# A change to a kernel

A Trainium2 kernel in Tile for eight cores. Each change is traced through the code before it is run; then its result is given, and at the end why.

## The inputs

From the reference program:

~~~python
D_MODEL = 2048
BATCH = 1
SEQ = 512
DEPTH = 1
EPS = 1e-6
MLA_HEADS = 8
QK_NOPE_DIM = 128
QK_ROPE_DIM = 64
V_HEAD_DIM = 128
QK_HEAD_DIM = QK_NOPE_DIM + QK_ROPE_DIM
Q_LORA_RANK = 512
KV_LORA_RANK = 512
MLA_WIDTH = MLA_HEADS * V_HEAD_DIM
CONV_GROUPS = 8
CONV_GROUP_DIM = 128
CONV_WIDTH = CONV_GROUPS * CONV_GROUP_DIM
MIX_WIDTH = MLA_WIDTH + CONV_WIDTH
CONV_KERNEL = 3
ROPE_THETA = 10000.0
Q_BLOCK = 128
IN_SPLITS = (Q_LORA_RANK, KV_LORA_RANK, QK_ROPE_DIM, CONV_WIDTH, CONV_WIDTH, CONV_WIDTH)
IN_WIDTH = sum(IN_SPLITS)
D_FF = 5632
kernel_name = "hymba_mla_shortconv_convffn_encoder_block"
_first_inputs = setup_float32
_narrow_inputs = setup_float32
~~~

The reference program's inputs, by name, type and shape, before any split over the cores:

~~~text
x: bfloat16 [1, 512, 2048]
attn_norm_g: bfloat16 [1, 2048]
w_in: bfloat16 [1, 2048, 4160]
q_a_norm_g: bfloat16 [1, 512]
kv_a_norm_g: bfloat16 [1, 512]
w_q_b: bfloat16 [1, 512, 1536]
w_kv_b: bfloat16 [1, 512, 2048]
sc_conv_w: bfloat16 [1, 3, 1024]
out_norm_attn_g: bfloat16 [1, 1024]
out_norm_conv_g: bfloat16 [1, 1024]
w_o: bfloat16 [1, 2048, 2048]
ffn_norm_g: bfloat16 [1, 2048]
w_ffn_up: bfloat16 [1, 2048, 11264]
ffn_conv_w: bfloat16 [1, 3, 11264]
ffn_conv_b: bfloat16 [1, 11264]
w_ffn_down: bfloat16 [1, 5632, 2048]
final_norm_g: bfloat16 [2048]
~~~

## The kernel

This version passes the check below.

~~~python
import math
import ml_dtypes
import numpy as np
from concourse import bass, mybir
BF = mybir.dt.bfloat16
F32 = mybir.dt.float32
HF = mybir.dt.float16
ACTF = mybir.ActivationFunctionType
OP = mybir.AluOpType
AX = mybir.AxisListType
PE = mybir.EngineType.PE
SP = mybir.EngineType.SP
EPS = 1e-6
S8 = ("core_a", "core_b", "hbm")
GROUPS = [list(range(8))]
NT = 4
def input_shard_spec():
    return {
        "x": (None, S8, None),
        "w_q_b": (None, None, S8),
        "w_kv_b": (None, None, S8),
        "sc_conv_w": (None, None, S8),
        "out_norm_attn_g": (None, S8),
        "out_norm_conv_g": (None, S8),
        "w_o": (None, None, S8),
        "ffn_norm_g": (None, S8),
        "w_ffn_down": (None, None, S8),
        "final_norm_g": (S8,),
    }
def _tables():
    pos = np.arange(512, dtype=np.float32)
    inv = (1.0 / (10000.0 ** (np.arange(0, 64, 2, dtype=np.float32) / 64))).astype(np.float32)
    ang = pos[None, :] * inv[:, None]
    cos, sin = np.cos(ang), np.sin(ang)
    rope = np.concatenate([cos, cos, -sin, sin], axis=0)
    eye = np.eye(128, dtype=np.float32)
    dup = np.zeros((128, 128), np.float32)
    for k in range(128):
        dup[k, k % 64] = 1.0
        dup[k, k % 64 + 64] = 1.0
    return np.concatenate([eye, dup], axis=1).astype(ml_dtypes.bfloat16), rope.astype(np.float16)
def kernel(tc, ins, outs):
    nc = tc.nc
    out = outs[0]
    V, A, G, T = nc.vector, nc.scalar, nc.gpsimd, nc.tensor
    x = ins["x"]
    w_in = ins["w_in"]
    def dep(later, earlier):
        tc.add_manual_dep(
            later.ins,
            earlier.ins.name,
            mybir.DependencyInfo(mybir.DependencyClass.Sync, mybir.DependencyReason.DATA),
            reason="load order",
        )
    from contextlib import ExitStack
    with ExitStack() as es:
        cp = es.enter_context(tc.sbuf_pool(name="cp", bufs=1))
        ps = es.enter_context(tc.psum_pool(name="ps", bufs=1))
        es.enter_context(tc.manual_schedule(engines={PE, SP, mybir.EngineType.Activation, mybir.EngineType.DVE, mybir.EngineType.Pool}))
        def acc(name, dt=F32, n=512):
            return ps.tile([128, n], dt, name=name, tag="acc", bufs=6)
        def small(name, shape, dt=F32):
            return ps.tile(shape, dt, name=name, tag="small", bufs=2)
        tabb = cp.tile([128, 256], BF, name="tabb")
        eye = tabb[:, 0:128]
        dup = tabb[:, 128:256]
        ropet = cp.tile([128, 512], HF, name="ropet")
        rope = ropet[:]
        onesb = cp.tile([128, 128], BF, name="onesb")
        mhalf = cp.tile([128, 8], F32, name="mhalf")
        garow = cp.tile([16, 128], BF, name="garow", tag="garow")
        lrow = cp.tile([8, 128], BF, name="lrow")
        urow = cp.tile([8, 704], BF, name="urow")
        ga = cp.tile([128, 16], F32, name="ga")
        vec = cp.tile([128, 7], F32, name="vec")
        lvec = cp.tile([128, 8], F32, name="lvec")
        uvec = cp.tile([128, 48], F32, name="uvec")
        wo = cp.tile([128, 16, 256], BF, name="wo")
        UC = (256, 448)
        ug = [cp.tile([128, 16, c], BF, name=f"ug{i}") for i, c in enumerate(UC)]
        uv = [cp.tile([128, 16, c], BF, name=f"uv{i}") for i, c in enumerate(UC)]
        wd = cp.tile([128, 5, 8, 256], BF, name="wd")
        wdh = cp.tile([128, 4, 256], BF, name="wdh")
        gfin = cp.tile([128, 256], BF, name="gfin")
        r3 = [cp.tile([128, 8, 2, 260], BF, name=f"r3{h}") for h in range(2)]
        x2 = cp.tile([128, NT, 256], F32, name="x2")
        r2b = cp.tile([128, 512], F32, name="r2b")
        p1 = tc.sbuf_pool(name="p1", bufs=1)
        q1 = p1.__enter__()
        xT = [q1.tile([128, 8, 256], BF, name=f"xT{i}") for i in range(4)]
        rC = q1.tile([128, 8, 66], BF, name="rC")
        xra = q1.tile([64, 8, 256], BF, name="xra")
        xr = q1.tile([128, NT, 256], BF, name="xr")
        xo2 = q1.tile([64, 2048], BF, name="xo2")
        wg = [q1.tile([128, 16, 128], BF, name=f"wg{i}") for i in range(2)]
        wq = q1.tile([128, 4, 256], BF, name="wq")
        wkv = q1.tile([128, 4, 256], BF, name="wkv")
        payx = [q1.tile([128, 256], BF, name=f"payx{i}") for i in range(4)]
        payc = q1.tile([128, 66], BF, name="payc")
        pay1 = q1.tile([128, 512], HF, name="pay1")
        r1 = q1.tile([128, 8, 512], HF, name="r1")
        pays = q1.tile([128, 16], BF, name="pays")
        rs = q1.tile([128, 8, 16], BF, name="rs")
        payk = q1.tile([128, 64], HF, name="payk")
        rk = q1.tile([128, 8, 64], HF, name="rk")
        payy = [q1.tile([128, 264], BF, name=f"payy{h}") for h in range(2)]
        ry = [q1.tile([128, 8, 264], BF, name=f"ry{h}") for h in range(2)]
        payo = [q1.tile([128, 264], BF, name=f"payo{h}") for h in range(2)]
        ro = [q1.tile([128, 8, 264], BF, name=f"ro{h}") for h in range(2)]
        pay3 = [q1.tile([128, 260], BF, name=f"pay3{t}") for t in range(NT)]
        rx2 = q1.tile([128, 512], F32, name="rx2")
        rx4 = q1.tile([128, NT], F32, name="rx4")
        rx4s = q1.tile([128, NT], F32, name="rx4s")
        gcol = q1.tile([128, 1], F32, name="gcol")
        ropeo = q1.tile([128, 64], F32, name="ropeo")
        roperx = q1.tile([128, 64], F32, name="roperx")
        csq = q1.tile([128, 512], BF, name="csq", tag="csq")
        qa_ = q1
        xo = qa_.tile([128, 1024], BF, name="xo", tag="xo")
        wc = qa_.tile([128, 16, 128], BF, name="wc", tag="wc")
        wkr = qa_.tile([128, 16, 128], BF, name="wkr", tag="wkr")
        sqj = qa_.tile([128, 1024], BF, name="sqj", tag="sqj")
        tab_np, rope_np = _tables()
        tab_d = nc.inline_tensor(tab_np, name="tabs")
        rope_d = nc.inline_tensor(rope_np, name="ropes")
        spid = nc.sync.partition_id()
        A.dma_start(out=xo[:], in_=x[0].rearrange("t (h c) -> h t c", h=2))
        A.dma_start(out=tabb[:], in_=tab_d[:, :])
        A.dma_start(out=garow[:], in_=ins["attn_norm_g"][0].rearrange("(k p) -> k p", p=128))
        gpid = nc.gpsimd.partition_id()
        def win(off, k0=0, k1=16):
            return w_in[0, k0 * 128:k1 * 128, bass.ds(spid * 128 + off, 128)].rearrange("(k p) c -> p k c", p=128)
        nc.sync.dma_start(out=wc[:], in_=win(0))
        A.dma_start(out=lrow[0:4, :], in_=ins["q_a_norm_g"][0].rearrange("(k p) -> k p", p=128))
        A.dma_start(out=lrow[4:8, :], in_=ins["kv_a_norm_g"][0].rearrange("(k p) -> k p", p=128))
        cw = ins["ffn_conv_w"][0].rearrange("t (h c) -> h t c", h=2)
        cb = ins["ffn_conv_b"][0].rearrange("(h c) -> h c", h=2)
        for h in range(2):
            nc.sync.dma_start(out=urow[3 * h:3 * h + 3, :], in_=cw[h, :, bass.ds(spid * 704, 704)])
        nc.sync.dma_start(out=urow[6:8, :], in_=cb[:, bass.ds(spid * 704, 704)])
        V.memset(onesb[:], 1.0)
        V.memset(mhalf[:], -0.5)
        shared = xT + [rC, r1, rs, rk, ry[0], ry[1], ro[0], ro[1], r3[0], r3[1], xra]
        cc = es.enter_context(ExitStack())
        c1 = cc.enter_context(tc.collective(replica_groups=GROUPS, shared_outs=[b[:] for b in shared], sems=19))
        def hilo(dst, src, n, eps=0.0):
            V.tensor_scalar(dst[:, 0:n], src, eps, None, OP.add)
            return V.scalar_tensor_tensor(dst[:, n:2 * n], src, eps, dst[:, 0:n], OP.add, OP.subtract)
        def words(pay, c0, n, senders):
            w = pay[:, c0:c0 + 4 * n].bitcast(F32)
            V.memset(w[:, n:2 * n], EPS / senders)
            return w[:, 0:n]
        wy = [words(payy[h], 256, 2, 8) for h in range(2)]
        wo_ = [words(payo[h], 256, 2, 8) for h in range(2)]
        ws = words(pays, 0, 4, 4)
        w3 = [words(pay3[t], 256, 1, 8) for t in range(NT)]
        def sumr(dst, rcv, n):
            V.tensor_reduce(dst, rcv.bitcast(F32).rearrange("p r (s t) -> p t r s", s=2), AX.XY, OP.add)
        def bcast(coll, i, dst, src, pat):
            dst, src = dst[:], src[:]
            if src.dtype == BF:
                dst, src = dst.bitcast(F32), src.bitcast(F32)
            inc = coll.remote_dma_broadcast_einops(dst, src, remote_sem=coll.sems[i], repeat=pat)
            coll.wait_inc(coll.sems[i], inc, acquire=[dst])
            return coll.last_trigger
        P2 = "R p f -> S p R f"
        def rsqrt(dst, src):
            G.tensor_tensor(dst, src, mhalf[0:src.shape[0], 0:src.shape[-1]], OP.pow)
        def bc(name, r, dst, pool):
            hl = pool.tile([128, 2 * NT], BF, name=f"hl_{name}")
            hilo(hl[:], r, NT)
            for t in range(NT):
                for s in range(2):
                    T.matmul(dst[:, t * 128:(t + 1) * 128], hl[:, s * NT + t:s * NT + t + 1].to_broadcast([128, 128]), eye,
                             start=(s == 0), stop=(s == 1))
        def warm(n):
            pw = small("pw", [128, 256])
            for i in range(n):
                T.matmul(pw[:], onesb[:], onesb[:].unsqueeze(1).to_broadcast([128, 2, 128]), start=True, stop=True,
                         skip_group_check=True)
        warm(13)
        pg = small("pg", [128, 16], BF)
        T.transpose(pg[:], garow[:], eye[0:16, 0:16])
        V.tensor_copy(ga[:], pg[:])
        for i in range(4):
            pt = acc(f"pt{i}", BF, 256)
            for b in range(2):
                kk = i * 2 + b
                T.transpose(pt[:, b * 128:(b + 1) * 128], xo[:, kk * 128:(kk + 1) * 128], eye)
            V.tensor_tensor(
                payx[i][:].rearrange("p (b h t) -> p b h t", h=2, b=2),
                pt[:].rearrange("p (b h t) -> p b h t", b=2, h=2),
                ga[:].rearrange("p (h b) -> p b h", h=2)[:, i * 2:i * 2 + 2, :].unsqueeze(3).to_broadcast([128, 2, 2, 64]),
                OP.mult,
            )
            if i < 3:
                bcast(c1, (10, 11, 13)[i], xT[i], payx[i], P2)
            else:
                for b in range(2):
                    bs = slice(b * 128, b * 128 + 128)
                    bcast(c1, (14, 18)[b], xT[i][:, :, bs], payx[i][:, bs], P2)
        vrow = cp.tile([7, 128], BF, name="vrow", tag="garow")
        nc.sync.dma_start(out=vrow[0:1, :], in_=ins["out_norm_attn_g"][:, :])
        nc.sync.dma_start(out=vrow[1:2, :], in_=ins["out_norm_conv_g"][:, :])
        nc.sync.dma_start(out=vrow[2:4, :], in_=ins["ffn_norm_g"][0].rearrange("(k p) -> k p", p=128))
        nc.sync.dma_start(out=vrow[4:7, :], in_=ins["sc_conv_w"][0])
        warm(10)
        def xk(k):
            h, b = divmod(k, 8)
            c0 = (b % 2 * 2 + h) * 64
            return xT[b // 2][:, :, c0:c0 + 64]
        KORD = [0, 1, 8, 9, 2, 3, 10, 11, 4, 5, 12, 13, 6, 14, 7, 15]
        pc = [acc(f"pc{h}", F32, 256) for h in range(2)]
        def c_mm(n, h):
            k = KORD[n]
            T.matmul(pc[h][:], wc[:, k, :], xk(k)[:, 4 * h:4 * h + 4, :], start=(n == 0), stop=(n == 15))
        ssx = q1.tile([128, 1], F32, name="ssx")
        A.activation(sqj[:], xo[:], ACTF.Square, scale=2048 ** -0.5, accum_out=ssx[:])
        sxh = q1.tile([128, 2], BF, name="sxh")
        hilo(sxh[:], ssx[:], 1, EPS / 2)
        pss = small("pss", [128, 1])
        for s in range(2):
            T.matmul(pss[:], dup, sxh[:, s:s + 1], start=(s == 0), stop=(s == 1))
        warm(4)
        mse = q1.tile([128, 1], F32, name="mse")
        V.tensor_copy(mse[:], pss[:])
        rxo = q1.tile([128, 1], F32, name="rxo")
        rsqrt(rxo[:], mse[:])
        V.tensor_copy(payc[:, 64:65], rxo[:])
        V.tensor_copy(payc[:, 65:66], rxo[:])
        for n in range(4):
            for h in range(2):
                c_mm(n, h)
        prx = small("prx", [128, 64])
        T.matmul(prx[:], payc[0:64, 64:65].to_broadcast([64, 128]), eye[0:64, 0:64], start=True, stop=True)
        lastx = V.tensor_copy(payc[:, 0:64], prx[:])
        bcast(c1, 0, rC, payc, P2)
        d = nc.sync.dma_start(out=wkv[:], in_=ins["w_kv_b"][0].rearrange("(k p) c -> p k c", p=128))
        dep(d, lastx)
        nc.sync.dma_start(out=ropet[:], in_=rope_d[:, :])
        rxb = rC[:, :, 0:64]
        pl = small("pl", [128, 8], BF)
        T.transpose(pl[:], lrow[:], eye[0:8, 0:8])
        V.tensor_copy(lvec[:], pl[:])
        G.tensor_copy(gcol[:], lvec[:, bass.ds(gpid, 1)])
        goa, goc, gf = vec[:, 0:1], vec[:, 1:2], vec[:, 2:4]
        scw = vec[:, 4:7]
        for hh in range(2):
            V.tensor_copy(rx4[64 * hh:64 * hh + 64, :], rC[64 * hh:64 * hh + 64, hh:8:2, 64])
        V.tensor_tensor(rx4s[:], rx4[:], rx4[:], OP.mult)
        for n in range(4, 14):
            for h in range(2):
                c_mm(n, h)
        for h in range(2):
            for n in range(14, 16):
                c_mm(n, h)
        for h in range(2):
            hs = slice(256 * h, 256 * h + 256)
            lastc = V.scalar_tensor_tensor(
                pay1[:, hs].rearrange("p (r t) -> p r t", r=4), pc[h][:].rearrange("p (r t) -> p r t", r=4), gcol[:],
                rxb[:, 4 * h:4 * h + 4, :], OP.mult, OP.mult)
            bcast(c1, (1, 15)[h], r1[:, :, hs], pay1[:, hs], P2)
            A.activation(csq[:, hs], pc[h][:], ACTF.Square)
        d = nc.sync.dma_start(out=wkr[:, :, 0:64], in_=w_in[0, :, 1024:1088].rearrange("(k p) c -> p k c", p=128))
        dep(d, lastc)
        pcs = small("pcs", [128, NT])
        for t in range(NT):
            T.matmul(pcs[:, t:t + 1], csq[:, t * 128:(t + 1) * 128], onesb[:, 0:1], start=True, stop=True)
        lasts = V.scalar_tensor_tensor(ws, pcs[:], 1.0 / 512, rx4s[:], OP.mult, OP.mult)
        bcast(c1, 2, rs, pays, P2)
        d = nc.sync.dma_start(out=wq[:, :, 0:192], in_=ins["w_q_b"][0].rearrange("(k p) c -> p k c", p=128))
        dep(d, lasts)
        nc.sync.dma_start(out=xo2[:], in_=x[0, :, :])
        nc.sync.dma_start(out=wg[0][:, 0:8, :], in_=win(1088 + 1024, 0, 8))
        pv = small("pv", [128, 7], BF)
        T.transpose(pv[:], vrow[:], eye[0:7, 0:7])
        V.tensor_copy(vec[:], pv[:])
        pz = {}
        def conv_mm(i, n0=0, n1=16):
            if i not in pz:
                pz[i] = acc(f"pz{i}")
            for n in range(n0, n1):
                k = n
                T.matmul(pz[i][:], wg[i][:, k, :], xk(k), start=(n == 0), stop=(n == 15))
        qb = q1
        qn = qb.tile([128, 512], HF, name="qn", tag="qn")
        qa = qb.tile([128, 512], HF, name="qa")
        kn = qb.tile([128, 512], HF, name="kn")
        vv = qb.tile([128, NT, 128], BF, name="vv")
        ssq = qb.tile([128, 2, NT], F32, name="ssq")
        ssq8 = ssq[:].rearrange("p a b -> p (a b)")
        rqk = qb.tile([128, 2, NT], F32, name="rqk")
        rqs = qb.tile([128, NT], F32, name="rqs")
        rkv = rqk[:, 1, :]
        pkn = acc("pkn")
        pvv = acc("pvv")
        for h in range(2):
            hs = slice(256 * h, 256 * h + 256)
            for k in range(4):
                T.matmul(pkn[:, hs], wkv[:, k, 0:128], r1[:, 4 + k, hs], start=(k == 0), stop=(k == 3))
            for t in (2 * h, 2 * h + 1):
                for k in range(4):
                    T.matmul(pvv[:, t * 128:(t + 1) * 128], r1[:, 4 + k, t * 128:(t + 1) * 128], wkv[:, k, 128:256],
                             start=(k == 0), stop=(k == 3))
        G.tensor_copy(ropeo[:], ropet[:, bass.ds(gpid * 64, 64)])
        V.tensor_tensor(roperx[:], ropeo[:], payc[:, 0:64], OP.mult)
        def q_stat(i):
            sumr(ssq[:, i, :], rs[:, 4 * i:4 * i + 4, :], NT)
            rsqrt(rqk[:, i, :], ssq[:, i, :])
        q_stat(1)
        V.tensor_copy(wkr[:, :, 64:96], wkr[:, :, 32:64])
        V.tensor_copy(wkr[:, :, 96:128], wkr[:, :, 0:32])
        pk = small("pk", [128, 64])
        for k in range(16):
            h, b = divmod(k, 8)
            c0 = (b % 2 * 2 + h) * 64
            T.matmul(pk[:], wkr[:, k, :], payx[b // 2][:, c0:c0 + 64], start=(k == 0), stop=(k == 15))
        prkv = acc("prkv")
        bc("rkv", rkv, prkv, qb)
        kro = q1.tile([128, 64], HF, name="kro")
        V.tensor_tensor(kro[:], pk[:], roperx[:], OP.mult)
        pk2 = small("pk2", [128, 64])
        T.matmul(pk2[:], dup, kro[:], start=True, stop=True)
        lastk = V.tensor_copy(payk[:], pk2[:])
        bcast(c1, 3, rk, payk, P2)
        q_stat(0)
        rkvb = qb.tile([128, 512], F32, name="rkvb", tag="rkvb")
        A.copy(rkvb[:], prkv[:])
        pqn = acc("pqn")
        for k in range(4):
            T.matmul(pqn[:], wq[:, k, 0:128], r1[:, k, :], start=(k == 0), stop=(k == 3))
        A.copy(qn[:], pqn[:])
        V.tensor_copy(wq[:, :, 192:224], wq[:, :, 160:192])
        V.tensor_copy(wq[:, :, 224:256], wq[:, :, 128:160])
        V.tensor_tensor(kn[:], pkn[:], rkvb[:], OP.mult)
        pqa = acc("pqa")
        for k in range(4):
            T.matmul(pqa[:], wq[:, k, 128:256], r1[:, k, :], start=(k == 0), stop=(k == 3))
        V.tensor_scalar(rqs[:], rqk[:, 0, :], 1.0 / math.sqrt(192.0), None, OP.mult)
        for h in range(2):
            hs = slice(256 * h, 256 * h + 256)
            V.tensor_tensor(qa[:, hs], pqa[:, hs], rope[:, hs], OP.mult)
        for t in range(NT):
            A.activation(vv[:, t, :], pvv[:, t * 128:(t + 1) * 128], ACTF.Copy, scale=rkv[:, t:t + 1])
        G.tensor_tensor(rx2[:].rearrange("p (r t) -> p r t", r=8), rxb, rxb, OP.mult)
        inc = c1.remote_dma_broadcast_einops(xra[:], xo2[:], remote_sem=c1.sems[12], rearrange="R p (S c) -> S p R c")
        c1.wait_inc(c1.sems[12], inc, acquire=[xra[:]])
        w_up = ins["w_ffn_up"]
        def wup(base, c0, n):
            return w_up[0, :, bass.ds(spid * 704 + base + c0, n)].rearrange("(k p) c -> p k c", p=128)
        d = nc.sync.dma_start(out=wg[0][:, 8:16, :], in_=win(1088 + 1024, 8, 16))
        dep(d, lastk)
        nc.sync.dma_start(out=wg[1][:], in_=win(1088 + 2048))
        wg.append(q1.tile([128, 16, 128], BF, name="wg2", tag="wc"))
        nc.sync.dma_start(out=wg[2][:], in_=win(1088))
        nc.sync.dma_start(out=wo[:], in_=ins["w_o"][0].rearrange("(k p) c -> p k c", p=128))
        nc.sync.dma_start(out=ug[0][:], in_=wup(0, 0, 256))
        mx = qb.tile([128, NT], F32, name="mx")
        nb = qb.tile([128, NT], F32, name="nb")
        sm = qb.tile([128, NT], F32, name="sm")
        ri = qb.tile([128, NT], F32, name="ri")
        pr = [qb.tile([128, 512], BF, name=f"pr{t}") for t in range(NT)]
        pT = qb.tile([128, NT, 512], BF, name="pT", tag="wkr")
        def soft_a(t):
            ss = acc(f"ss{t}")
            c = slice(t * 128, (t + 1) * 128)
            T.matmul(ss[:], qn[:, c], kn[:], start=True, stop=False)
            T.matmul(ss[:], qa[:, c], rk[:].rearrange("p r c -> p (r c)"), start=False, stop=True)
            V.tensor_reduce(mx[:, t:t + 1], ss[:], AX.X, OP.max)
            V.scalar_tensor_tensor(nb[:, t:t + 1], mx[:, t:t + 1], -1.0, rqs[:, t:t + 1], OP.mult, OP.mult)
            A.activation(pr[t][:], ss[:], ACTF.Exp, bias=nb[:, t:t + 1], scale=rqs[:, t:t + 1],
                         accum_out=sm[:, t:t + 1])
        def soft_b(t):
            V.reciprocal(ri[:, t:t + 1], sm[:, t:t + 1])
            V.tensor_scalar(pr[t][:], pr[t][:], ri[:, t:t + 1], None, OP.mult)
        conv_mm(0, 0, 3)
        soft_a(0)
        soft_a(1)
        soft_b(0)
        soft_a(2)
        soft_b(1)
        soft_a(3)
        soft_b(2)
        soft_b(3)
        zs0 = qb.tile([128, 512], F32, name="zs0", tag="rkvb")
        tp = qb.tile([128, 514], BF, name="tp")
        cu = qb.tile([128, 512], F32, name="cu")
        osq = qb.tile([128, 512], BF, name="osq")
        def pv_t(t):
            pp = acc("pp", BF, 512)
            for k in range(NT):
                T.transpose(pp[:, k * 128:(k + 1) * 128], pr[t][:, k * 128:(k + 1) * 128], eye)
            A.copy(pT[:, :, t * 128:(t + 1) * 128], pp[:].rearrange("p (k c) -> p k c", k=NT))
        def pv_a(h):
            po = acc("po", F32, 256)
            hs = slice(h * 256, (h + 1) * 256)
            for k in range(NT):
                T.matmul(po[:], vv[:, k, :], pT[:, k, hs], start=(k == 0), stop=(k == NT - 1))
            A.activation(osq[:, hs], po[:], ACTF.Square, scale=1024 ** -0.5)
            V.tensor_scalar(payo[h][:, 0:256], po[:], goa, None, OP.mult)
        def pv_b(h):
            pos = small("pos", [128, 2])
            for j in range(2):
                t = 2 * h + j
                T.matmul(pos[:, j:j + 1], osq[:, t * 128:(t + 1) * 128], onesb[:, 0:1], start=True, stop=True)
            last = V.tensor_copy(wo_[h], pos[:])
            bcast(c1, 4 + h, ro[h], payo[h], P2)
            return last
        conv_mm(0, 3, 16)
        V.tensor_tensor(zs0[:], pz[0][:], rx2[:], OP.mult)
        pv_t(0)
        pv_t(1)
        conv_mm(1, 0, 4)
        pv_a(0)
        pv_t(2)
        pv_t(3)
        conv_mm(1, 4, 8)
        lasto = pv_b(0)
        pv_a(1)
        conv_mm(1, 8, 12)
        pv_b(1)
        conv_mm(1, 12, 16)
        V.memset(tp[:, 0:1], 0.0)
        V.memset(tp[:, 513:514], 0.0)
        V.tensor_tensor(tp[:, 1:513], pz[1][:], zs0[:], OP.mult)
        for h in range(2):
            c0 = 256 * h
            A.mul(cu[:, c0:c0 + 256], tp[:, 1 + c0:257 + c0], scw[:, 1:2])
        def conv_cu(h):
            c0 = 256 * h
            cuh = cu[:, c0:c0 + 256]
            V.scalar_tensor_tensor(cuh, tp[:, c0:c0 + 256], scw[:, 0:1], cuh, OP.mult, OP.add)
            V.scalar_tensor_tensor(cuh, tp[:, 2 + c0:258 + c0], scw[:, 2:3], cuh, OP.mult, OP.add)
        conv_cu(0)
        pz2 = [acc(f"pz2{h}", F32, 256) for h in range(2)]
        def gate_b(h, n0=0, n1=16):
            for n in range(n0, n1):
                k = n
                T.matmul(pz2[h][:], wg[2][:, k, :], xk(k)[:, 4 * h:4 * h + 4, :], start=(n == 0), stop=(n == 15))
        gate_b(0)
        for hh in range(2):
            G.tensor_copy(xr[64 * hh:64 * hh + 64, :, :], xra[:, hh:8:2, :])
        yv = qb.tile([128, 512], BF, name="yv", tag="csq")
        ysq = qb.tile([128, 512], BF, name="ysq", tag="qn")
        def y_a(h):
            hs = slice(h * 256, (h + 1) * 256)
            V.tensor_tensor(yv[:, hs], pz2[h][:], cu[:, hs], OP.mult)
            A.activation(ysq[:, hs], yv[:, hs], ACTF.Square, scale=1024 ** -0.5)
            V.tensor_scalar(payy[h][:, 0:256], yv[:, hs], goc, None, OP.mult)
        def y_b(h):
            pys = small("pys", [128, 2])
            for j in range(2):
                t = 2 * h + j
                T.matmul(pys[:, j:j + 1], ysq[:, t * 128:(t + 1) * 128], onesb[:, 0:1], start=True, stop=True)
            last = V.tensor_tensor(wy[h], pys[:], rx4s[:, 2 * h:2 * h + 2], OP.mult)
            bcast(c1, 6 + h, ry[h], payy[h], P2)
            return last
        ra = qb.tile([128, NT], F32, name="ra")
        rc = qb.tile([128, NT], F32, name="rc")
        def stat(dst, sums_ap, tag):
            nn = sums_ap.shape[2] // 4
            tmp = qb.tile([128, nn], F32, name=f"st_{tag}")
            sumr(tmp[:], sums_ap, nn)
            rsqrt(dst, tmp[:])
        xc = qb.tile([128, NT, 256], F32, name="xc")
        x2h = qb.tile([128, NT, 256], BF, name="x2h", tag="sqj")
        pat, pcv = {}, {}
        def attn_stat(h):
            stat(ra[:, 2 * h:2 * h + 2], ro[h][:, :, 256:264], f"ra{h}")
        def conv_stat(h):
            stat(rc[:, 2 * h:2 * h + 2], ry[h][:, :, 256:264], f"rc{h}")
        def conv_stat_b(h):
            V.tensor_tensor(rc[:, 2 * h:2 * h + 2], rc[:, 2 * h:2 * h + 2], rx4[:, 2 * h:2 * h + 2], OP.mult)
        def attn_mm(t):
            h, j = divmod(t, 2)
            pat[t] = acc(f"pat{t}", F32, 256)
            for k in range(8):
                T.matmul(pat[t][:], ro[h][:, k, j * 128:(j + 1) * 128], wo[:, k, :], start=(k == 0), stop=(k == 7))
        def attn_ev(t):
            V.scalar_tensor_tensor(xc[:, t, :], pat[t][:], ra[:, t:t + 1], xr[:, t, :], OP.mult, OP.add)
        def conv_mm2(t):
            h, j = divmod(t, 2)
            pcv[t] = acc(f"pcv{t}", F32, 256)
            for k in range(8):
                T.matmul(pcv[t][:], ry[h][:, k, j * 128:(j + 1) * 128], wo[:, 8 + k, :], start=(k == 0), stop=(k == 7))
        def conv_ev2(t):
            V.scalar_tensor_tensor(x2h[:, t, :], pcv[t][:], rc[:, t:t + 1], xc[:, t, :], OP.mult, OP.add)
            return A.activation(yv[:, 0:256], x2h[:, t, :], ACTF.Square, scale=2048 ** -0.5, accum_out=w3[t])
        def conv_wo(t):
            conv_mm2(t)
            conv_ev2(t)
        p2 = {}
        def x2_tr(t):
            p2[t] = acc(f"p2{t}", BF, 256)
            for f in range(2):
                T.transpose(p2[t][:, f * 128:f * 128 + 128], x2h[:, t, f * 128:(f + 1) * 128], eye)
        def x2_send(t):
            last = V.tensor_tensor(pay3[t][:, 0:256].rearrange("p (f c) -> p f c", f=2), p2[t][:].rearrange("p (f c) -> p f c", f=2),
                            gf.unsqueeze(2).to_broadcast([128, 2, 128]), OP.mult)
            h, j = divmod(t, 2)
            bcast(c1, (8, 9, 16, 17)[t], r3[h][:, :, j, :], pay3[t], P2)
            return last
        def x2_fp(t):
            V.scalar_tensor_tensor(x2[:, t, :], pcv[t][:], rc[:, t:t + 1], xc[:, t, :], OP.mult, OP.add)
        w_dn = ins["w_ffn_down"]
        def load_wd(j):
            return nc.sync.dma_start(
                out=wd[:, j, :, :],
                in_=w_dn[0].rearrange("(r q) c -> q r c", q=704)[j * 128:(j + 1) * 128])
        y_a(0)
        conv_cu(1)
        gate_b(1)
        y_b(0)
        y_a(1)
        attn_stat(0)
        attn_mm(0)
        y_b(1)
        attn_stat(1)
        attn_mm(1)
        attn_ev(0)
        attn_ev(1)
        conv_mm2(0)
        conv_stat(0)
        conv_stat_b(0)
        conv_ev2(0)
        conv_mm2(1)
        x2_tr(0)
        conv_stat(1)
        conv_ev2(1)
        x2_send(0)
        attn_mm(2)
        x2_tr(1)
        x2_send(1)
        conv_stat_b(1)
        attn_ev(2)
        x2_fp(0)
        attn_mm(3)
        conv_mm2(2)
        x2_fp(1)
        attn_ev(3)
        conv_ev2(2)
        conv_mm2(3)
        x2_tr(2)
        conv_ev2(3)
        last2 = x2_send(2)
        x2_fp(2)
        x2_fp(3)
        r2 = cp.tile([128, NT], F32, name="r2")
        r2hl = cp.tile([128, 8], BF, name="r2hl")
        pr2 = acc("pr2")
        def r2_stat(h):
            h2 = slice(2 * h, 2 * h + 2)
            tmp = cp.tile([128, 2], F32, name=f"st_r2{h}")
            V.tensor_reduce(tmp[:], r3[h][:, :, :, 256:260].bitcast(F32).rearrange("p r j s -> p j r s"), AX.XY, OP.add)
            rsqrt(r2[:, h2], tmp[:])
            hilo(r2hl[:, 4 * h:4 * h + 4], r2[:, h2], 2)
        def r2_bc(h):
            for j in range(2):
                t = 2 * h + j
                for s in range(2):
                    c = 4 * h + 2 * s + j
                    T.matmul(pr2[:, t * 128:(t + 1) * 128], r2hl[:, c:c + 1].to_broadcast([128, 128]), eye,
                             start=(s == 0), stop=(s == 1))
            A.copy(r2b[:, h * 256:(h + 1) * 256], pr2[:, h * 256:(h + 1) * 256])
        pus = {}
        def up_mm(j, gate, halves=(0, 1), ks=range(16)):
            if (j, gate) not in pus:
                pus[(j, gate)] = acc(f"pu{j}{int(gate)}")
            pu_ = pus[(j, gate)]
            if j < 5:
                w = (ug if gate else uv)[0 if j < 2 else 1]
                c0 = (j if j < 2 else j - 2) * 128
            else:
                w, c0 = wmix, 0
            for h in halves:
                for k in ks:
                    T.matmul(pu_[:, h * 256:(h + 1) * 256], w[:, k, c0:c0 + 128], r3[h][:, k // 2, :, (k % 2) * 128:(k % 2) * 128 + 128],
                             start=(k == 0), stop=(k == 15))
            return pu_
        up_mm(0, True, (0,), range(0, 8))
        x2_tr(3)
        last3 = x2_send(3)
        pu = small("pu", [128, 48], BF)
        for j in range(5):
            T.transpose(pu[:, 8 * j:8 * j + 8], urow[:, j * 128:(j + 1) * 128], eye[0:8, 0:8])
        T.transpose(pu[:, 40:48], urow[:, 576:704], eye[0:8, 0:8])
        V.tensor_copy(uvec[:], pu[:])
        pm = small("pm", [64, 8], BF)
        T.transpose(pm[:], urow[:, 640:704], eye[0:8, 0:8])
        um = cp.tile([128, 4], F32, name="um")
        V.tensor_copy(um[0:64, 0:3], pm[:, 0:3])
        V.tensor_copy(um[0:64, 3:4], pm[:, 6:7])
        V.tensor_copy(um[64:128, 0:3], uvec[64:128, 43:46])
        V.tensor_copy(um[64:128, 3:4], uvec[64:128, 47:48])
        up_mm(0, True, (0,), range(8, 16))
        d = nc.sync.dma_start(out=uv[0][:], in_=wup(5632, 0, 256))
        dep(d, last3)
        nc.sync.dma_start(out=ug[1][:], in_=wup(0, 256, 448))
        nc.sync.dma_start(out=uv[1][:], in_=wup(5632, 256, 448))
        for j in range(5):
            load_wd(j)
        for half in range(2):
            nc.sync.dma_start(
                out=wdh[64 * half:64 * half + 64, :, :],
                in_=w_dn[0].rearrange("(m h q) c -> h q m c", h=2, q=704)[half, 640:704])
        nc.sync.dma_start(out=gfin[:], in_=ins["final_norm_g"][:].unsqueeze(0).to_broadcast([128, 256]))
        r2_stat(0)
        r2_stat(1)
        cc.close()
        p1.__exit__(None, None, None)
        q2 = es.enter_context(tc.sbuf_pool(name="p2", bufs=1, reuse_waits="tile"))
        ar = [q2.tile([128, 8, 512], BF, name=f"ar{j}") for j in range(6)]
        r4 = [q2.tile([128, 8, 260], BF, name=f"r4{t}") for t in range(NT - 1)]
        r4 += [q2.tile([128, 8, 192], BF, name="r43"), q2.tile([128, 8, 70], BF, name="r44")]
        av = [q2.tile([128, 512], BF, name=f"av{j}") for j in range(6)]
        pay4 = [q2.tile([128, 260], BF, name=f"pay4{t}") for t in range(NT - 1)]
        pay4 += [q2.tile([128, 192], BF, name="pay43"), q2.tile([128, 70], BF, name="pay44")]
        w4 = [words(pay4[t], 256, 1, 8) for t in range(NT - 1)]
        w44 = pay4[4][:, 64:70].bitcast(F32)
        V.memset(w44[:, 2:3], EPS / 8)
        w4 += [w44[:, 0:1], w44[:, 1:2]]
        cc2 = es.enter_context(ExitStack())
        c2 = cc2.enter_context(tc.collective(replica_groups=GROUPS, shared_outs=[b[:] for b in ar], sems=6))
        prs = [q2.tile([128, 514], BF, name=f"prs{i}") for i in range(3)]
        for i in range(3):
            V.memset(prs[i][:, 0:1], 0.0)
            V.memset(prs[i][:, 513:514], 0.0)
        cnt = [0]
        wmix = q2.tile([128, 16, 128], BF, name="wmix")
        def up_ew(pu_, w0, w1, w2, bb, name):
            p = prs[cnt[0] % 3]
            cnt[0] += 1
            u = q2.tile([128, 512], F32, name=f"u_{name}", tag="u", bufs=4)
            V.tensor_tensor(p[:, 1:513], pu_[:], r2b[:], OP.mult)
            A.activation(u[:], p[:, 1:513], ACTF.Identity, scale=w1, bias=bb)
            V.scalar_tensor_tensor(u[:], p[:, 0:512], w0, u[:], OP.mult, OP.add)
            V.scalar_tensor_tensor(u[:], p[:, 2:514], w2, u[:], OP.mult, OP.add)
            return u
        def silu(dst, src):
            A.activation(dst, src, ACTF.Silu)
        sg = {}
        def taps(j, half):
            return [uvec[:, 8 * j + c:8 * j + c + 1] for c in (3 * half, 3 * half + 1, 3 * half + 2, 6 + half)]
        def gate_ew(j):
            u = up_ew(pus[(j, True)], *taps(j, 0), f"g{j}")
            s = q2.tile([128, 512], BF, name=f"sg{j}", tag="sg", bufs=3)
            silu(s[:], u[:])
            sg[j] = s
        def val_ew(j):
            u = up_ew(pus[(j, False)], *taps(j, 1), f"v{j}")
            V.tensor_tensor(av[j][:], u[:], sg[j][:], OP.mult)
            bcast(c2, j, ar[j], av[j], P2)
        up_mm(1, True, (0,))
        r2_bc(0)
        up_mm(0, True, (1,))
        r2_bc(1)
        gate_ew(0)
        up_mm(1, True, (1,))
        gate_ew(1)
        for j in (0, 1):
            up_mm(j, False)
            val_ew(j)
        G.tensor_copy(wmix[:, :, 0:64], ug[1][:, :, 384:448])
        G.tensor_copy(wmix[:, :, 64:128], uv[1][:, :, 384:448])
        for j in (2, 3):
            up_mm(j, True)
            gate_ew(j)
        for j in (2, 3):
            up_mm(j, False)
            val_ew(j)
        up_mm(5, True)
        u = up_ew(pus[(5, True)], um[:, 0:1], um[:, 1:2], um[:, 2:3], um[:, 3:4], "m")
        s = q2.tile([128, 512], BF, name="sg5", tag="sg", bufs=3)
        silu(s[64:128, :], u[0:64, :])
        V.tensor_tensor(av[5][64:128, :], u[64:128, :], s[64:128, :], OP.mult)
        inc = c2.remote_dma_broadcast_einops(ar[5][64:128], av[5][64:128], remote_sem=c2.sems[5], repeat=P2)
        c2.wait_inc(c2.sems[5], inc, acquire=[ar[5][64:128]])
        up_mm(4, True)
        gate_ew(4)
        up_mm(4, False)
        val_ew(4)
        G.tensor_copy(ar[5][0:64, 1:8:2, :], ar[5][64:128, 0:8:2, :])
        cc2.close()
        c3 = es.enter_context(tc.collective(replica_groups=GROUPS, shared_outs=[b[:] for b in r4], sems=5))
        LAST = NT - 1
        parts = [(t, 0, 256) for t in range(LAST)] + [(LAST, 0, 192), (LAST, 192, 64)]
        pd = [acc(f"pd{i}", F32, n) for i, (_, _, n) in enumerate(parts)]
        started = set()
        def dn_j(i, j, last=False):
            t, c0, n = parts[i]
            ts = slice(t * 128, t * 128 + 128)
            nr = 8 if j < 5 else 4
            for r in range(nr):
                if j < 5:
                    lhs, rhs = ar[j][:, r, ts], wd[:, j, r, c0:c0 + n]
                else:
                    lhs, rhs = ar[5][:, 2 * r + 1, ts], wdh[:, r, c0:c0 + n]
                T.matmul(pd[i][:], lhs, rhs, start=i not in started, stop=last and r == nr - 1, skip_group_check=True)
                started.add(i)
        def finish(t):
            st = q2.tile([128, 1], F32, name=f"fs{t}")
            if t < LAST:
                sumr(st[:], r4[t][:, :, 256:260], 1)
            else:
                V.tensor_reduce(st[:], r4[4][:, :, 64:70].bitcast(F32), AX.XY, OP.add)
            rf = q2.tile([128, 1], F32, name=f"rf{t}")
            rsqrt(rf[:], st[:])
            ot = q2.tile([128, 8, 256], BF, name=f"ot{t}", tag="ot", bufs=2)
            if t < LAST:
                V.tensor_scalar(ot[:], r4[t][:, :, 0:256], rf[:], None, OP.mult)
            else:
                A.mul(ot[:, :, 192:256], r4[4][:, :, 0:64], rf[:])
                V.tensor_scalar(ot[:, :, 0:192], r4[3][:], rf[:], None, OP.mult)
            return ot
        def store(t, ot):
            return nc.sync.dma_start(out=out[0, t * 128:(t + 1) * 128, :], in_=ot[:].rearrange("p r c -> p (r c)"))
        def tail(i):
            t, c0, n = parts[i]
            x3 = q2.tile([128, 256], F32, name=f"x3{i}", tag="x3", bufs=2)
            V.tensor_tensor(x3[:, 0:n], pd[i][:], x2[:, t, c0:c0 + n], OP.add)
            s3 = q2.tile([128, 256], BF, name=f"s3{i}", tag="s3", bufs=2)
            if i <= LAST:
                A.activation(s3[:, 0:n], x3[:, 0:n], ACTF.Square, scale=2048 ** -0.5, accum_out=w4[i])
            else:
                V.scalar_tensor_tensor(s3[:, 0:n], x3[:, 0:n], 1.0 / 2048, x3[:, 0:n], OP.mult, OP.mult, accum_out=w4[i])
            last = V.tensor_tensor(pay4[i][:, 0:n], x3[:, 0:n], gfin[:, c0:c0 + n], OP.mult)
            bcast(c3, i, r4[i], pay4[i], P2)
            return last
        for j in (0, 1):
            for i in range(LAST):
                dn_j(i, j)
        for i in range(LAST + 2):
            for j in (0, 1, 2, 3, 5, 4):
                if j > 1 or i >= LAST:
                    dn_j(i, j, j == 4)
            lastp = tail(i)
            if 0 < i < LAST:
                store(i - 1, finish(i - 1))
            elif i == LAST:
                held = finish(LAST - 1)
        dep(store(LAST - 1, held), lastp)
        store(LAST, finish(LAST))
~~~

## The check

Each version is built for the chip and then run in the instruction-level simulator with its race detector on. The run must end, and the outputs must be finite and agree with the reference within bounds. A version can fail by a data race, a semaphore race, a deadlock, NaN or inf, wrong values, a read of memory that it has not written, or a refusal by the build. The simulator fills memory that was never written with NaN and refuses most reads of bytes that still belong to an earlier tile. Tile gives a tile its slot at its first write; tiles of one tag take their slots in the order in which the code first writes them, while other ready work may be reordered; a deadlock over slots is found when the kernel is built.

## Change 1, to the kernel above

~~~diff
--- before.py
+++ after.py
@@ -112,7 +112,7 @@
         rx4 = q1.tile([128, NT], F32, name="rx4")
         rx4s = q1.tile([128, NT], F32, name="rx4s")
         gcol = q1.tile([128, 1], F32, name="gcol")
-        ropeo = q1.tile([128, 64], F32, name="ropeo")
+        ropeo = q1.tile([128, 64], HF, name="ropeo")
         roperx = q1.tile([128, 64], F32, name="roperx")
         csq = q1.tile([128, 512], BF, name="csq", tag="csq")
         qa_ = q1
@@ -235,9 +235,11 @@
         T.matmul(prx[:], payc[0:64, 64:65].to_broadcast([64, 128]), eye[0:64, 0:64], start=True, stop=True)
         lastx = V.tensor_copy(payc[:, 0:64], prx[:])
         bcast(c1, 0, rC, payc, P2)
-        d = nc.sync.dma_start(out=wkv[:], in_=ins["w_kv_b"][0].rearrange("(k p) c -> p k c", p=128))
+        d = nc.sync.dma_start(out=wg[0][:, 0:8, :], in_=win(1088 + 1024, 0, 8))
         dep(d, lastx)
-        nc.sync.dma_start(out=ropet[:], in_=rope_d[:, :])
+        nc.sync.dma_start(out=wkv[:], in_=ins["w_kv_b"][0].rearrange("(k p) c -> p k c", p=128))
+        nc.sync.dma_start(out=ropeo[:], in_=rope_d[:, bass.ds(spid * 64, 64)])
+        nc.sync.dma_start(out=wg[0][:, 8:16, :], in_=win(1088 + 1024, 8, 16))
         rxb = rC[:, :, 0:64]
         pl = small("pl", [128, 8], BF)
         T.transpose(pl[:], lrow[:], eye[0:8, 0:8])
@@ -245,14 +247,8 @@
         G.tensor_copy(gcol[:], lvec[:, bass.ds(gpid, 1)])
         goa, goc, gf = vec[:, 0:1], vec[:, 1:2], vec[:, 2:4]
         scw = vec[:, 4:7]
-        for hh in range(2):
-            V.tensor_copy(rx4[64 * hh:64 * hh + 64, :], rC[64 * hh:64 * hh + 64, hh:8:2, 64])
-        V.tensor_tensor(rx4s[:], rx4[:], rx4[:], OP.mult)
-        for n in range(4, 14):
-            for h in range(2):
-                c_mm(n, h)
-        for h in range(2):
-            for n in range(14, 16):
+        for n0, n1, h in ((4, 8, 0), (4, 8, 1), (8, 12, 0), (8, 12, 1), (12, 16, 0), (12, 16, 1)):
+            for n in range(n0, n1):
                 c_mm(n, h)
         for h in range(2):
             hs = slice(256 * h, 256 * h + 256)
@@ -263,6 +259,9 @@
             A.activation(csq[:, hs], pc[h][:], ACTF.Square)
         d = nc.sync.dma_start(out=wkr[:, :, 0:64], in_=w_in[0, :, 1024:1088].rearrange("(k p) c -> p k c", p=128))
         dep(d, lastc)
+        for hh in range(2):
+            V.tensor_copy(rx4[64 * hh:64 * hh + 64, :], rC[64 * hh:64 * hh + 64, hh:8:2, 64])
+        V.tensor_tensor(rx4s[:], rx4[:], rx4[:], OP.mult)
         pcs = small("pcs", [128, NT])
         for t in range(NT):
             T.matmul(pcs[:, t:t + 1], csq[:, t * 128:(t + 1) * 128], onesb[:, 0:1], start=True, stop=True)
@@ -270,8 +269,9 @@
         bcast(c1, 2, rs, pays, P2)
         d = nc.sync.dma_start(out=wq[:, :, 0:192], in_=ins["w_q_b"][0].rearrange("(k p) c -> p k c", p=128))
         dep(d, lasts)
-        nc.sync.dma_start(out=xo2[:], in_=x[0, :, :])
-        nc.sync.dma_start(out=wg[0][:, 0:8, :], in_=win(1088 + 1024, 0, 8))
+        nc.sync.dma_start(out=ropet[:], in_=rope_d[:, :])
+        nc.sync.dma_start(out=wg[1][:, 0:8, :], in_=win(1088 + 2048, 0, 8))
+        G.tensor_tensor(rx2[:].rearrange("p (r t) -> p r t", r=8), rxb, rxb, OP.mult)
         pv = small("pv", [128, 7], BF)
         T.transpose(pv[:], vrow[:], eye[0:7, 0:7])
         V.tensor_copy(vec[:], pv[:])
@@ -292,17 +292,23 @@
         rqk = qb.tile([128, 2, NT], F32, name="rqk")
         rqs = qb.tile([128, NT], F32, name="rqs")
         rkv = rqk[:, 1, :]
+        zs0 = qb.tile([128, 512], F32, name="zs0")
+        conv_mm(0)
+        V.tensor_tensor(zs0[:], pz[0][:], rx2[:], OP.mult)
         pkn = acc("pkn")
         pvv = acc("pvv")
-        for h in range(2):
+        def kn_mm(h):
             hs = slice(256 * h, 256 * h + 256)
             for k in range(4):
                 T.matmul(pkn[:, hs], wkv[:, k, 0:128], r1[:, 4 + k, hs], start=(k == 0), stop=(k == 3))
+        def v_mm(h):
             for t in (2 * h, 2 * h + 1):
                 for k in range(4):
                     T.matmul(pvv[:, t * 128:(t + 1) * 128], r1[:, 4 + k, t * 128:(t + 1) * 128], wkv[:, k, 128:256],
                              start=(k == 0), stop=(k == 3))
-        G.tensor_copy(ropeo[:], ropet[:, bass.ds(gpid * 64, 64)])
+        kn_mm(0)
+        v_mm(0)
+        kn_mm(1)
         V.tensor_tensor(roperx[:], ropeo[:], payc[:, 0:64], OP.mult)
         def q_stat(i):
             sumr(ssq[:, i, :], rs[:, 4 * i:4 * i + 4, :], NT)
@@ -336,25 +342,24 @@
         pqa = acc("pqa")
         for k in range(4):
             T.matmul(pqa[:], wq[:, k, 128:256], r1[:, k, :], start=(k == 0), stop=(k == 3))
+        v_mm(1)
         V.tensor_scalar(rqs[:], rqk[:, 0, :], 1.0 / math.sqrt(192.0), None, OP.mult)
         for h in range(2):
             hs = slice(256 * h, 256 * h + 256)
             V.tensor_tensor(qa[:, hs], pqa[:, hs], rope[:, hs], OP.mult)
         for t in range(NT):
             A.activation(vv[:, t, :], pvv[:, t * 128:(t + 1) * 128], ACTF.Copy, scale=rkv[:, t:t + 1])
-        G.tensor_tensor(rx2[:].rearrange("p (r t) -> p r t", r=8), rxb, rxb, OP.mult)
         inc = c1.remote_dma_broadcast_einops(xra[:], xo2[:], remote_sem=c1.sems[12], rearrange="R p (S c) -> S p R c")
         c1.wait_inc(c1.sems[12], inc, acquire=[xra[:]])
         w_up = ins["w_ffn_up"]
         def wup(base, c0, n):
             return w_up[0, :, bass.ds(spid * 704 + base + c0, n)].rearrange("(k p) c -> p k c", p=128)
-        d = nc.sync.dma_start(out=wg[0][:, 8:16, :], in_=win(1088 + 1024, 8, 16))
+        d = nc.sync.dma_start(out=wg[1][:, 8:16, :], in_=win(1088 + 2048, 8, 16))
         dep(d, lastk)
-        nc.sync.dma_start(out=wg[1][:], in_=win(1088 + 2048))
         wg.append(q1.tile([128, 16, 128], BF, name="wg2", tag="wc"))
         nc.sync.dma_start(out=wg[2][:], in_=win(1088))
+        nc.sync.dma_start(out=xo2[:], in_=x[0, :, :])
         nc.sync.dma_start(out=wo[:], in_=ins["w_o"][0].rearrange("(k p) c -> p k c", p=128))
-        nc.sync.dma_start(out=ug[0][:], in_=wup(0, 0, 256))
         mx = qb.tile([128, NT], F32, name="mx")
         nb = qb.tile([128, NT], F32, name="nb")
         sm = qb.tile([128, NT], F32, name="sm")
@@ -373,7 +378,6 @@
         def soft_b(t):
             V.reciprocal(ri[:, t:t + 1], sm[:, t:t + 1])
             V.tensor_scalar(pr[t][:], pr[t][:], ri[:, t:t + 1], None, OP.mult)
-        conv_mm(0, 0, 3)
         soft_a(0)
         soft_a(1)
         soft_b(0)
@@ -382,9 +386,8 @@
         soft_a(3)
         soft_b(2)
         soft_b(3)
-        zs0 = qb.tile([128, 512], F32, name="zs0", tag="rkvb")
         tp = qb.tile([128, 514], BF, name="tp")
-        cu = qb.tile([128, 512], F32, name="cu")
+        cu = qb.tile([128, 512], F32, name="cu", tag="rkvb")
         osq = qb.tile([128, 512], BF, name="osq")
         def pv_t(t):
             pp = acc("pp", BF, 512)
@@ -392,7 +395,7 @@
                 T.transpose(pp[:, k * 128:(k + 1) * 128], pr[t][:, k * 128:(k + 1) * 128], eye)
             A.copy(pT[:, :, t * 128:(t + 1) * 128], pp[:].rearrange("p (k c) -> p k c", k=NT))
         def pv_a(h):
-            po = acc("po", F32, 256)
+            po = small("po", [128, 256])
             hs = slice(h * 256, (h + 1) * 256)
             for k in range(NT):
                 T.matmul(po[:], vv[:, k, :], pT[:, k, hs], start=(k == 0), stop=(k == NT - 1))
@@ -406,19 +409,20 @@
             last = V.tensor_copy(wo_[h], pos[:])
             bcast(c1, 4 + h, ro[h], payo[h], P2)
             return last
-        conv_mm(0, 3, 16)
-        V.tensor_tensor(zs0[:], pz[0][:], rx2[:], OP.mult)
+        conv_mm(1, 0, 4)
         pv_t(0)
         pv_t(1)
-        conv_mm(1, 0, 4)
+        conv_mm(1, 4, 6)
         pv_a(0)
         pv_t(2)
         pv_t(3)
-        conv_mm(1, 4, 8)
-        lasto = pv_b(0)
+        conv_mm(1, 6, 9)
+        pv_b(0)
         pv_a(1)
-        conv_mm(1, 8, 12)
-        pv_b(1)
+        conv_mm(1, 9, 12)
+        lasto = pv_b(1)
+        d = nc.sync.dma_start(out=ug[0][:], in_=wup(0, 0, 256))
+        dep(d, lasto)
         conv_mm(1, 12, 16)
         V.memset(tp[:, 0:1], 0.0)
         V.memset(tp[:, 513:514], 0.0)
~~~

### Trace

1. The diff, in order.
   - `ropeo` changes from F32 to HF.
   - After the `rC` broadcast, SP now issues `wg[0][:, 0:8]` (held by `dep(d, lastx)`), `wkv`, `ropeo` straight from `rope_d`, then `wg[0][:, 8:16]`. The `ropet` load leaves this place.
   - The `rx4`/`rx4s` copies move below the `csq` loop, and the `c_mm` order for n = 4..15 becomes blocks of four.
   - After `wq`, the loads of `xo2` and the first half of `wg[0]` leave. `ropet`, the first half of `wg[1]` and the Pool product `rx2` arrive.
   - `zs0` becomes a tile of its own. `conv_mm(0)` and the `zs0` product run before `pkn`. The `pkn`/`pvv` loops become `kn_mm`/`v_mm`, with `v_mm(1)` after `pqa`. The Pool copy into `ropeo` goes.
   - After the `xra` broadcast, the second half of `wg[1]` is loaded; `xo2` is loaded after `wg[2]`; the `ug[0]` load leaves.
   - `conv_mm(0, 0, 3)` before `soft_a(0)` goes. `cu` takes tag `rkvb`. `po` moves from `acc` to `small`.
   - The `conv_mm(1, ...)` pieces are resplit, and `ug[0]` is loaded behind `lasto` from `pv_b(1)`.

2. `ropeo`. The source `rope_d[:, bass.ds(spid * 64, 64)]` is HF [128, 64] and the destination is now HF [128, 64], so the SP DMA does not cast, which the Trainium skill reserves for the GpSimd queue (DMA: Bandwidth & Descriptors). For core 7 the columns are 448..511 of 512, inside. Its reader `V.tensor_tensor(roperx[:], ropeo[:], payc[:, 0:64], OP.mult)` comes later in the code. The removed Pool copy read `ropet` with the same offset. Closed.

3. `c_mm` order. Each `pc[h]` must see n = 0 first and n = 15 last. Trips: h = 0 takes 4..7, 8..11, 12..15, and h = 1 likewise, after n = 0..3 of the unchanged loop. Every n occurs once per h; `start` is at n = 0 and `stop` at n = 15. `pc[0]` and `pc[1]` are separate tiles. Closed.

4. `rx4`, `rx4s`. The first readers after the move: `lasts` reads `rx4s[:]`, and the copies stand above it. `y_b` and `conv_stat_b` are far below. Nothing between the old and new place reads either. Closed.

5. `wg[0]` and `conv_mm(0)`. `pz[0]` reads `wg[0][:, k, :]` for k = 0..15. Both halves, `win(1088 + 1024, 0, 8)` and `(…, 8, 16)`, are issued above the call. Do the SP loads wait on anything later in PE order? The first waits on `lastx`, which reads `prx`, a matmul before `c_mm(4, …)`. No cycle. `xk(k)` spans all four `xT` tiles, whose broadcasts and waits precede.

6. `rx2`. Pool writes it from `rxb = rC[:, :, 0:64]`, already received. The `zs0` product reads it after. Both inputs are in SBUF, so Pool is allowed. `zs0` reads one PSUM input, `pz[0]`, and one SBUF input, within VectorE's limit. Closed.

7. PSUM slots of `acc`, six. Order: pt0..3, pc0, pc1, then pz0, pkn, pvv, prkv, pqn, pqa, ss0... `pz0` takes a slot of a `pt`, whose reader is the `payx` product. `pqn` and `pqa` may need the slots of `pc0`/`pc1`, read by `lastc` and the `csq` squares, both earlier. `ss0` can take `pz0`'s slot, freed by the `zs0` product, which stands earlier in DVE order than anything of `soft_a`. `ss2` may need `pvv`, freed by the four `vv` activations that precede Exp in Activation order, and those need `v_mm(1)`, on PE before `soft_a(0)`. No cycle.

8. `pvv` group flags. `v_mm(0)` writes columns 0..255 and `v_mm(1)` columns 256..511 of one bank; each `t` completes its k = 0..3 chain before the next `t` opens, so a later `start` clears bits of finished columns only, and data stay. `pkn` is the same by halves. Closed.

9. `po` in `small`. [128, 256] F32 is 1024 bytes, under one bank. Two slots: `pk`, `pk2`, then po, pos, po, pos. Before the second `po`, the first one's readers (Square on `A`, `goa` product on `V`) stand earlier in their queues. Closed.

10. `cu` under tag `rkvb`. `rkvb`'s only reader is the `kn` product; `cu` is first written by `A.mul` much later. `zs0` takes its own 2 KiB and `cu` gives up its own 2 KiB, so space does not grow.

11. `xo2`. Who writes it before its first reader? The old load, `nc.sync.dma_start(out=xo2[:], in_=x[0, :, :])`, stood after `wq`. It is now below `nc.sync.dma_start(out=wg[2][:], in_=win(1088))`. The reader is unchanged: `c1.remote_dma_broadcast_einops(xra[:], xo2[:], remote_sem=c1.sems[12], …)`, printed before `w_up = ins["w_ffn_up"]`. So the read comes first in the code, and the sole write comes after it. Is there any other writer under that name? `xo2 = q1.tile([64, 2048], BF, name="xo2")` only declares it; no memset or other DMA names it, and it has its own tag, so no earlier tile fills it.

12. Could the later DMA be ordered ahead anyway? Dependencies follow the access history in trace order, so the load is at most a write after the read and must wait for the broadcast's reading. No `dep` points from the `xo2` DMA to the broadcast. The broadcast therefore sends bytes that nothing has written. `xra` then feeds `xr`, which feeds `xc` in `attn_ev`, so the bytes would also reach every output.

13. Remaining places. `wg[1]` is complete before `conv_mm(1, 0, 4)`: halves 0..8 and 8..16 are both issued above it, the second behind `lastk`. The `conv_mm(1)` pieces 0..4, 4..6, 6..9, 9..12, 12..16 cover all k once. `ug[0]` has its first reader in `up_mm(0, True, …)`, below its load; `lasto` is a DVE copy that does not depend on that load. `ropet` is loaded before `qa`. All closed.

14. Weighing. The `xo2` fault is independent of schedule: a read of a tile whose only write follows it in the code. The reader meets a tile with nothing in it, likely refused at that read. The unwritten read is met before any NaN in arithmetic. The forecast is a failure by a read of memory never written; a different label from the builder or a NaN report is the smaller possibility.

Verdict before the run: it reads memory that it has not written, or goes out of bounds (chance of passing: 3 in 100).

### Result

The version read memory that it had not written, or went out of bounds.

~~~text
concourse.bass_interp.WorkerFailure: Worker process crashed during simulation: 1 (exit code 1), 2 (exit code 1), 4 (exit code 1), 5 (exit code 1), 6 (exit code 1), 7 (exit code 1)
Worker 1 raised RuntimeError: Attempt to read data for sbuf tensor xo2_135 (id: 36) accessed memory that's uninitialized
(The other workers' errors are in this exception's `raised`, and on stderr.)
~~~

## Trying a fix

Step 11 found it: the message's xo2_135, tensor id 36, is the xo2 that the broadcast to xra on c1.sems[12] sends before its only load. The repair moves the broadcast and its wait_inc below that load, so the change's load order stays.

~~~diff
--- before.py
+++ after.py
@@ -350,6 +350,4 @@
         for t in range(NT):
             A.activation(vv[:, t, :], pvv[:, t * 128:(t + 1) * 128], ACTF.Copy, scale=rkv[:, t:t + 1])
-        inc = c1.remote_dma_broadcast_einops(xra[:], xo2[:], remote_sem=c1.sems[12], rearrange="R p (S c) -> S p R c")
-        c1.wait_inc(c1.sems[12], inc, acquire=[xra[:]])
         w_up = ins["w_ffn_up"]
         def wup(base, c0, n):
@@ -360,4 +358,6 @@
         nc.sync.dma_start(out=wg[2][:], in_=win(1088))
         nc.sync.dma_start(out=xo2[:], in_=x[0, :, :])
+        inc = c1.remote_dma_broadcast_einops(xra[:], xo2[:], remote_sem=c1.sems[12], rearrange="R p (S c) -> S p R c")
+        c1.wait_inc(c1.sems[12], inc, acquire=[xra[:]])
         nc.sync.dma_start(out=wo[:], in_=ins["w_o"][0].rearrange("(k p) c -> p k c", p=128))
         mx = qb.tile([128, NT], F32, name="mx")
~~~

The load now precedes the broadcast in the code, so the send waits for a real write. The load waits for lastk and the wc slot, both settled by work that needs no xra, and xra is first read in the copies into xr, far below. No tile or semaphore is added. The remaining risk is a second fault in the reordered conv_mm, PSUM slots or loads that the early stop hid; steps 5 to 10 make it small. Chance of passing: 87 in 100.

The patched version passed the check.

The run confirms that with the broadcast below the load the check passes and no second fault shows; the patched version was not run on a chip. The patch cures the fault: the send now reads written bytes. It gives up no part of the change; the exchange now waits for the later `xo2` load. Moving that load above the broadcast would be another place to mend, at the cost of the new load order. Both hunks ran together, so neither is proven alone.

## Why change 1 failed

Tile takes its dependencies from the access history in code order, so a read waits only for writes traced before it. A sole write below the read becomes a write that must follow it. In the kernel before the change the load stood above the broadcast, and a read-after-write dependency protected it.

A chip would be harmed too: the send would push whatever bytes lie in `xo2` to every core's `xra`, then through `xr` and `xc` into the output. That is settled by the code; on a chip it was not run.

The trace in hindsight. Step 11 decided it: the sole write of `xo2` below its sole read; step 12 rightly shut out a hidden ordering.

Step 7 is only cautious where it says "`ss2` may need `pvv`". In the failing version `acc` goes pt0..3, pc0, pc1, pz0, pkn, pvv, prkv, pqn, pqa, ss0..ss3. The same step's "`pqn` and `pqa` may need the slots of `pc0`/`pc1`" holds, being tiles 11 and 12 against 5 and 6.

The patched version keeps every other edit of the change and passed, so the simulator met no fault in what steps 2 to 10 and 13 closed.

To carry over. When a change moves a load later among other loads, find every reader that needs the bytes it loads, remote broadcasts included, and check that each still comes after the load in the code, since Tile orders a read only behind writes already traced.
